# A change to a kernel

A Trainium2 kernel in Tile. Each change is traced through the code before it is run; then its result is given, and at the end why.

## The inputs

From the reference program:

~~~python
D_MODEL = 1024
BATCH = 1
SEQ = 512
DEPTH = 1
HEAD_DIM = 64
POOL_WINDOWS = (2, 4, 8, 16)
POOL_WIDTH = D_MODEL // 4
POOL_GROUP = POOL_WIDTH // len(POOL_WINDOWS)
RWKV_WIDTH = 3 * D_MODEL // 8
RWKV_HEADS = RWKV_WIDTH // HEAD_DIM
DECAY_LORA = 64
ICLR_LORA = 64
GATE_LORA = 128
VRES_LORA = 32
RWKV_GN_EPS = 64e-5
RWKV_COLS = 3 * RWKV_WIDTH + DECAY_LORA + ICLR_LORA + GATE_LORA
MLSTM_WIDTH = D_MODEL - POOL_WIDTH - RWKV_WIDTH
MLSTM_HEADS = MLSTM_WIDTH // HEAD_DIM
MLSTM_CONV = 4
MLSTM_CHUNK = 64
MLSTM_COLS = 4 * MLSTM_WIDTH + 2 * MLSTM_HEADS
D_MIX = POOL_WIDTH + RWKV_WIDTH + MLSTM_WIDTH
D_IN = POOL_WIDTH + RWKV_COLS + MLSTM_COLS
N_EXPERTS = 32
TOP_K = 4
D_FF = D_MODEL
SWIGLU_LIMIT = 7.0
SWIGLU_ALPHA = 1.702
MOE_BLOCK = 256
LN_EPS = 1e-5
DEEPNORM_ALPHA = (2 * DEPTH) ** 0.25
DEEPNORM_BETA = (8 * DEPTH) ** -0.25
kernel_name = 'hybrid_pool_rwkv7_mlstm_moe_deepnorm'
F32 = jnp.float32
~~~

The reference program's inputs, by name, type and shape:

~~~text
x: float32 [1, 512, 1024]
w_in: float32 [1, 1024, 3212]
pool_w: float32 [1, 4, 64, 64]
pool_scale: float32 [1, 256]
rwkv_mu: float32 [1, 1408]
rwkv_w0: float32 [1, 384]
rwkv_w2: float32 [1, 64, 384]
rwkv_a0: float32 [1, 384]
rwkv_a2: float32 [1, 64, 384]
rwkv_g2: float32 [1, 128, 384]
rwkv_kk_scale: float32 [1, 384]
rwkv_ka: float32 [1, 384]
rwkv_rk: float32 [1, 6, 64]
rwkv_lnx_g: float32 [1, 384]
rwkv_lnx_b: float32 [1, 384]
rwkv_v0: float32 [0, 384]
rwkv_v1: float32 [0, 1024, 32]
rwkv_v2: float32 [0, 32, 384]
mlstm_conv_w: float32 [1, 4, 768]
mlstm_conv_b: float32 [1, 768]
mlstm_b_i: float32 [1, 6]
mlstm_b_f: float32 [1, 6]
mlstm_norm_g: float32 [1, 384]
w_out: float32 [1, 1024, 1024]
ln1_g: float32 [1, 1024]
ln1_b: float32 [1, 1024]
router_w: float32 [1, 1024, 32]
router_b: float32 [1, 32]
w_gate_up: float32 [1, 32, 1024, 2048]
b_gate_up: float32 [1, 32, 2048]
w_down: float32 [1, 32, 1024, 1024]
b_down: float32 [1, 32, 1024]
ln2_g: float32 [1, 1024]
ln2_b: float32 [1, 1024]
~~~

## The kernel

This version passes the check below. Parts that the changes do not touch are left out, as marked.

~~~python
import math
from contextlib import ExitStack
import numpy as np
import concourse.bass as bass
import concourse.tile as tile
from concourse import mybir
import concourse._compat as _compat
def _warn_once_fixed(msg, *args, **kwargs):
    kwargs.pop("level", None)
_compat.warn_once_per_call_stack = _warn_once_fixed
_compat.log.warn_once_per_call_stack = _warn_once_fixed
try:
    bass.log.warn_once_per_call_stack = _warn_once_fixed
except Exception:
    pass
F32 = mybir.dt.float32
F32R = mybir.dt.float32r
BF = mybir.dt.bfloat16
I32 = mybir.dt.int32
U32 = mybir.dt.uint32
AF = mybir.ActivationFunctionType
OP = mybir.AluOpType
AX = mybir.AxisListType
PSUM = bass.MemoryType.PSUM
DRAM = bass.MemoryType.DRAM
T, D, NT, NK = 512, 1024, 4, 8
NE, FF = 32, 1024
KAPPA = math.exp(-0.5)
ALPHA = 2.0 ** 0.25
CAP = 96
OB = 104
PADROWS = 128
CONST_W = {}
def _consts():
    P = np.arange(128)
# ... lines 36 to 42 left out
    sel = np.zeros((128, 3, 128))
# ... lines 44 to 56 left out
    cols["iota32"] = np.tile(np.arange(32)[None], (128, 1))
# ... lines 58 to 69 left out
CONSTS, CAT = _consts()
PROWS = [("mu", 11), ("w0", 3), ("a0", 3), ("kks", 3), ("ka", 3), ("rk", 3),
# ... lines 72 to 76 left out
NPR = _n
SLOTS = {"x": (2048, 4), "r": (2048, 10), "t": (2064, 4), "v": (2048, 3)}
WC = 520
class Trunk:
    def __init__(self, ctx, tc, a):
        self.ctx, self.tc, self.nc, self.a = ctx, tc, tc.nc, a
    def setup(self):
        nc, tc, a = self.nc, self.tc, self.a
        self.cp = cp = self.ctx.enter_context(tc.tile_pool(name="const", bufs=1))
        self.dp = self.ctx.enter_context(tc.tile_pool(name="dram", bufs=1, space=DRAM))
        self.ident = cp.tile([128, 128], F32, name="ident")
        nc.scalar.dma_start(self.ident, a["consts"][:, 0:128])
        self.C = cp.tile([128, CONSTS.shape[1] - 128], F32, name="cst")
        nc.scalar.dma_start(self.C, a["consts"][:, 128:])
        self.c = {k: self.C[:, o - 128:o - 128 + n] for k, (o, n) in CAT.items() if k != "ident"}
        self.wd = self.dp.tile([6, T], F32, name="wd")
        self.tab = self.dp.tile([NE * 512, 2], F32, name="tab")
        self.hd = self.dp.tile([T + PADROWS, D], F32, name="hd")
        self.yd = self.dp.tile([T + PADROWS, D], F32, name="yd")
    def params(self):
        nc, a, cp = self.nc, self.a, self.sp
        prow = cp.tile([NPR, 128], F32, name="prow")
        for key, src in (("mu", a["rwkv_mu"]), ("w0", a["rwkv_w0"]), ("a0", a["rwkv_a0"]),
                         ("kks", a["rwkv_kk_scale"]), ("ka", a["rwkv_ka"]), ("rk", a["rwkv_rk"]),
                         ("cw", a["mlstm_conv_w"]), ("cb", a["mlstm_conv_b"]), ("ps", a["pool_scale"])):
# ... lines 102 to 106 left out
        self.pc = cp.tile([128, NPR], F32, name="pcol")
        nc.vector.tensor_copy(self.pc, p[:, :NPR])
        self.omm = cp.tile([128, 11], F32, name="omm")
        nc.vector.tensor_scalar(self.omm, self.col("mu", 0, 11), -1.0, 1.0, OP.mult, OP.add)
        self.half = cp.tile([128, 9], F32, name="half")
        for i, key in enumerate(("w0", "a0", "ka")):
            nc.vector.tensor_scalar(self.half[:, 3 * i:3 * i + 3], self.col(key, 0, 3), 0.5, None, OP.mult)
    def slot(self, tag, name, dt=F32):
        n, bufs = SLOTS[tag]
        return (self.vp if tag == "v" else self.gp).tile([128, n], dt, name=name, tag=tag, bufs=bufs)
    def col(self, key, j, n=1):
        return self.pc[:, PAT[key] + j:PAT[key] + j + n]
    def bank(self, tag="ps"):
        return self.ps.tile([128, 512], F32, name=tag, tag=tag, bufs=4 if tag == "ps" else 2)
    def split(self, src, hi, lo, eng=None):
        nc = self.nc
        nc.scalar.activation(hi, src, AF.Copy)
        return (eng or nc.vector).tensor_tensor(lo, src, hi, OP.subtract)
    def wtiles(self, k, n):
        return [self.wp.tile([128, WC], dt, name=nm, tag=nm, bufs=self.wbufs[nm])[:, :k * n].rearrange("p (k c) -> p k c", k=k)
                for nm, dt in (("wraw", F32), ("whi", F32R), ("wlo", F32R))]
    def bcast(self, t, src, n):
        return self.nc.scalar.dma_start(t, bass.AP(tensor=src.tensor, offset=src.offset, ap=[[0, 128], [1, n]]))
# ... lines 130 to 147 left out
    def load_w(self, c0, n, m, eng=None):
        src = self.a["w_in"].rearrange("(k p) c -> p k c", p=128)
        out = []
        for q in range(0, NK, m):
            raw, hi, lo = self.wtiles(m, n)
            self.nc.sync.dma_start(raw, src[:, q:q + m, c0:c0 + n])
            self.split(raw, hi, lo, eng)
            out += [(hi[:, k], lo[:, k]) for k in range(m)]
        return out
    def inproj_T(self, c0, eng=None):
        nc = self.nc
        w = self.load_w(c0, 128, 4, eng)
        p = self.bank("pi")
        for k in range(NK):
            xh, xl = self.xhi[k // 4][:, k % 4], self.xlo[k // 4][:, k % 4]
            hi, lo = w[k]
            nc.tensor.matmul(p, hi, xh, start=(k == 0), stop=False)
            nc.tensor.matmul(p, hi, xl, start=False, stop=False)
            nc.tensor.matmul(p, lo, xh, start=False, stop=(k == NK - 1))
        return p
# ... lines 168 to 215 left out
    def ml_gates(self):
        nc = self.nc
        raw, hi, lo = self.wtiles(NK, 38)
        src = self.a["w_in"].rearrange("(k p) c -> p k c", p=128)
        bias = self.sp.tile([38, 1], F32, name="gbias")
# ... lines 221 to 234 left out
        m, w, one = (s2[0:6, q * 512:q * 512 + 512] for q in range(3))
        QT = s2[:, 1536:2048]
# ... lines 237 to 244 left out
        nc.scalar.activation(ab, ab, AF.Exp, scale=-1.0)
# ... lines 246 to 263 left out
            nc.tensor.matmul(p[:, 4 * j:4 * j + 4], self.c["sel"][0:6, j * 128:j * 128 + 128], wl, start=True, stop=True)
        self.cdec = self.sp.tile([128, 3, 4], F32, name="cdec")
# ... lines 266 to 269 left out
        self.Q = self.sp.tile([128, 4, 4, 6], F32, name="Q")
        nc.vector.tensor_copy(self.Q, p.rearrange("p (i q r) -> p i q r", i=4, q=4)[:, :, :, 0:6])
    def ml_ready(self):
        nc = self.nc
        self.Cb = [z[:, 1536:1926].rearrange("p (j v) -> p j v", j=3) for z in self.sqk]
        self.CF = self.sV1[:, 1560:1950].rearrange("p (j v) -> p j v", j=3)
        for z in self.sqk:
            nc.gpsimd.memset(z[:, 1536:1926], 0.0)
    def ml_scores(self, i):
# ... lines 279 to 281 left out
        DW = s[:, 0:768].rearrange("p (h t) -> p h t", h=6)
        ke = s[:, 768:1152].rearrange("p (h v) -> p h v", h=6)
        nc.sync.dma_start(DW, bass.AP(tensor=self.wd.tensor, offset=self.wd.offset + i * 128, ap=[[0, 128], [T, 6], [1, 128]]))
# ... lines 285 to 301 left out
    def ml_state(self, i, s, st):
        nc = self.nc
        t = slice(i * 128, i * 128 + 128)
        DW = s[:, 0:768].rearrange("p (h t) -> p h t", h=6)
# ... lines 306 to 341 left out
        yf, dn = s[:, 768:1152], s[:, 1152:1158]
# ... lines 343 to 356 left out
    def rsqrt(self, y, v, t):
        nc = self.nc
        nc.vector.tensor_scalar(y.bitcast(I32), v.bitcast(I32), 1, None, OP.logical_shift_right)
        nc.vector.tensor_scalar(y.bitcast(I32), y.bitcast(I32), -1, 0x5F3759DF, OP.mult, OP.add)
        for _ in range(3):
            nc.vector.scalar_tensor_tensor(t, y, -0.5, y, OP.mult, OP.mult)
            nc.vector.tensor_tensor(t, t, v, OP.mult)
            nc.vector.scalar_tensor_tensor(y, t, 1.5, y, OP.add, OP.mult)
    def head_norm(self, src, dst, eps):
        nc, sm = self.nc, self.sp
        st = sm.tile([128, 6, 6], F32, name="bst", bufs=2)
        mv = sm.tile([128, 6, 2], F32, name="bmv", bufs=2)
        rs = sm.tile([128, 4, 6], F32, name="brs", bufs=2)
# ... lines 370 to 377 left out
    def pool(self):
        nc, c = self.nc, self.c
        s0 = self.slot("v", "pbd")
        bd = s0[:, 0:256].rearrange("p (j c) -> p j c", j=2)
# ... lines 382 to 385 left out
        self.yp = self.sp.tile([128, 512], F32, name="yp")
# ... lines 387 to 410 left out
    def shift_mix(self, p, j, dst):
        nc = self.nc
        nc.scalar.activation(dst, p, AF.Copy, scale=self.omm[:, j:j + 1])
        nc.vector.scalar_tensor_tensor(dst[:, 1:], p[:, :T - 1], self.col("mu", j), dst[:, 1:], OP.mult, OP.add)
    def rwkv_lora(self):
# ... lines 416 to 422 left out
        self.one = self.sp.tile([128, 4, 129], BF, name="one")
# ... lines 424 to 428 left out
        nc.scalar.activation(self.gd, self.gd, AF.Tanh, scale=0.5)
# ... lines 430 to 437 left out
        self.rt = [sv[:, 1536:2048], sb[:, 1536:2048]]
        self.R = []
# ... lines 440 to 447 left out
        self.bon = self.sp.tile([128, NT, 3, 2], F32, name="bon")
        self.bonT = self.sp.tile([128, 512], F32, name="bonT")
        nc.gpsimd.memset(self.bonT, 0.0)
        self.Fs = self.sp.tile([128, 3, NT], F32, name="Fs")
# ... lines 452 to 456 left out
    def rwkv_prep(self, j):
        nc, c = self.nc, self.c
        h = self.half
        def proj(n):
            return self.inproj_T(256 + {"r": 0, "k": 384, "v": 768}[n] + 128 * j, nc.gpsimd if j else None)
# ... lines 462 to 473 left out
        mid = self.sp.tile([128, 4, 1], F32, name="mid", bufs=2)
        nc.vector.tensor_copy(mid, cs[:, :, 64:65])
        nc.vector.tensor_tensor(cs, cs, mid.to_broadcast([128, 4, 129]), OP.subtract)
        nc.scalar.activation(E, cs, AF.Exp, scale=-KAPPA)
        nc.scalar.activation(Ei, cs, AF.Exp, scale=KAPPA)
# ... lines 479 to 484 left out
        nc.scalar.activation(kk, k, AF.Square, scale=self.col("kks", j))
# ... lines 486 to 499 left out
        rt = self.rt[j]
# ... lines 501 to 508 left out
        ktt = s1[:, 1032:1544]
        def flip(src, dst, eng):
            p = self.bank()
            for i in range(NT):
                nc.tensor.transpose(p[:, i * 128:(i + 1) * 128], src[:, i * 128:(i + 1) * 128], self.ident)
            (nc.scalar.activation(dst, p.rearrange("p (i c) -> p i c", i=NT), AF.Copy) if eng else
             nc.vector.tensor_copy(dst, p.rearrange("p (i c) -> p i c", i=NT)))
# ... lines 516 to 530 left out
    def rwkv_scores(self, j):
        nc, c = self.nc, self.c
        at, bt, kt, cj = self.pj[j]
        rt = self.rt[j]
        for i in range(NT):
            ti = slice(i * 128, i * 128 + 128)
            tm = self.sp.tile([128, 2, 2, 128], F32, name="mkv", bufs=2)
# ... lines 538 to 557 left out
    def rwkv_base(self):
# ... lines 559 to 564 left out
        md, xd = (self.dp.tile([128, 24, 32], F32, name=n) for n in ("md", "xd"))
# ... lines 566 to 582 left out
        for q in range(4):
            (nc.scalar if q % 2 else nc.sync).dma_start(quad(xd)[q], xb[24 * q:24 * q + 24])
        nc.sync.dma_start(xtc, xd)
        nc.vector.transpose(sb[:, 1280:2048], sb[:, 512:1280])
        self.base_out = (xtc, xc)
    def after(self, ins, what):
        self.tc.add_manual_dep(ins.ins, what.ins.name, mybir.DependencyInfo(mybir.DependencyClass.NoSync, mybir.DependencyReason.DATA),
                               reason="storage")
    def rwkv_base_out(self):
        nc = self.nc
        xtc, xc = self.base_out
        self.XT, self.X = [], []
        sx = self.slot("x", "X")
        self.after(nc.gpsimd.memset(sx[0:64, :1536], 0.0), self.m_ins)
        self.lnxb = self.w2t
        self.bcast(self.lnxb, self.a["rwkv_lnx_b"], 384)
        for q2 in range(2):
            s1 = self.slot("x", "XT")
            self.after(nc.gpsimd.memset(s1[:, :1536], 0.0), self.m_ins)
            for ii in range(2):
                i = 2 * q2 + ii
                XT = s1[:, ii * 768:ii * 768 + 768].rearrange("p (h t) -> p h t", h=6)
                X = sx[:, i * 384:i * 384 + 384].rearrange("p (h t) -> p h t", h=6)
                for q in range(4):
                    b = slice(32 * q, 32 * q + 32)
                    nc.scalar.activation(XT[b, :, b], xtc[b, 6 * i:6 * i + 6], AF.Copy)
                    if q < 2:
                        nc.vector.tensor_copy(X[b, :, b], xc[b, 6 * i:6 * i + 6])
                self.XT.append(XT)
                self.X.append(X)
        self.yb = sx
        p = self.bank()
        for i in range(NT):
            nc.tensor.transpose(p[:, i * 128:i * 128 + 128], self.bonT[:, i * 128:i * 128 + 128], self.ident)
        nc.scalar.activation(self.bon, p.rearrange("p (i j h) -> p i j h", i=NT, j=4)[:, :, 0:3, 0:2], AF.Copy)
    def rwkv_inv(self, i):
        nc = self.nc
        X, XT, M, R = self.X[i], self.XT[i], self.M[i][0], self.R[i]
        xtc, xc = (z[:, 6 * i:6 * i + 6] for z in self.base_out)
        W = R.rearrange("p h c -> p (h c)").rearrange("p (k h c) -> p k h c", k=2, h=6)
        m = M.rearrange("p h t -> p (h t)")
        AT = m[:, 0:384].rearrange("p (j t) -> p j t", j=3)
        U = m[:, 384:768].rearrange("p (h v) -> p h v", h=6)
        YB = self.yb[:, 384 * i:384 * i + 384].rearrange("p (h v) -> p h v", h=6)
        for b in (0, 64):
            lo, hi = slice(b, b + 32), slice(b + 32, b + 64)
            YA = YB[:, :, 0:32] if b else self.yb[:, 1536 + 256 * (i % 2):1728 + 256 * (i % 2)].rearrange("p (h v) -> p h v", h=6)
# ... lines 630 to 642 left out
        lo, hi = slice(0, 64), slice(64, 128)
# ... lines 644 to 665 left out
    def rwkv_chain(self, i, st, w):
        nc = self.nc
        W, AT, U, _ = w
        yrk = self.M[i][2]
        if i == 0:
            U = W[:, 1]
# ... lines 672 to 691 left out
        py = self.bank()
# ... lines 693 to 717 left out
    def prod3(self, o, x, w, first, last):
        nc = self.nc
        nc.tensor.matmul(o, x[0], w[0], start=first, stop=False)
        nc.tensor.matmul(o, x[0], w[1], start=False, stop=False)
        nc.tensor.matmul(o, x[1], w[0], start=False, stop=last)
# ... lines 723 to 755 left out
    def out_second_weights(self):
# ... lines 757 to 759 left out
        for z in range(2):
            for q, k in enumerate((2, 3, 4)):
                raw = self.wp.tile([128, WC], F32, name="wraw", tag="wraw", bufs=self.wbufs["wraw"])[:, :512]
# ... lines 763 to 768 left out
        for t, n in ((self.lng, "ln1_g"), (self.lnb, "ln1_b")):
            src = self.a[n]
            d = nc.scalar.dma_start(t, bass.AP(tensor=src.tensor, offset=src.offset, ap=[[0, 128], [1, D]]))
            self.after(d, self.gate_ins)
        self.rw = self.sp.tile([128, NK, NE], F32, name="rw")
        nc.scalar.dma_start(self.rw, self.a["router_w"].rearrange("(k p) e -> p k e", p=128))
        self.rb = self.sp.tile([128, NE], F32, name="rb")
        self.bcast(self.rb, self.a["router_b"], NE)
    def layer_norm(self, sm, r, g, b):
        nc = self.nc
        st = sm.tile([128, 2, 6], F32, name="lst", bufs=2)
        mv = sm.tile([128, 8], F32, name="lmv", bufs=2)
        for q in range(2):
            nc.vector.bn_stats(st[:, q], r[:, 512 * q:512 * q + 512])
        nc.vector.bn_aggr(mv[:, 0:2], st)
        nc.vector.tensor_scalar(mv[:, 2:3], mv[:, 1:2], 1e-5, None, OP.add)
        self.rsqrt(mv[:, 3:4], mv[:, 2:3], mv[:, 4:5])
        nc.vector.scalar_tensor_tensor(mv[:, 5:6], mv[:, 0:1], -1.0, mv[:, 3:4], OP.mult, OP.mult)
        for q in range(2):
            c = slice(512 * q, 512 * q + 512)
            nc.scalar.activation(r[:, c], r[:, c], AF.Identity, bias=mv[:, 5:6], scale=mv[:, 3:4])
            nc.vector.tensor_tensor(r[:, c], r[:, c], g[:, c], OP.mult)
            (nc.gpsimd if q else nc.vector).tensor_tensor(r[:, c], r[:, c], b[:, c], OP.add)
    def out_second(self, i, mixr):
        nc, sp, c = self.nc, self.sp, self.c
        mr = [self.wp.tile([128, WC], F32R, name=nm, tag=nm, bufs=self.wbufs[nm])[:, :384].rearrange("p (k t) -> p k t", k=3) for nm in ("whi", "wlo")]
# ... lines 795 to 808 left out
    def out_route(self, i):
        nc, sp, c = self.nc, self.sp, self.c
# ... lines 811 to 814 left out
        ah = s[:, 1024:2048]
        for q in range(2):
            p = self.bank()
            for k in range(4):
                nc.tensor.transpose(p[:, k * 128:k * 128 + 128], r[:, (4 * q + k) * 128:(4 * q + k) * 128 + 128], self.ident)
            nc.scalar.activation(hT[:, 4 * q:4 * q + 4], p.rearrange("p (k t) -> p k t", k=4), AF.Copy)
        nc.scalar.activation(ah, r, AF.Copy, scale=ALPHA)
        nc.scalar.dma_start(self.yd[t], ah)
        p = self.bank()
        for k in range(NK):
            o = 32 * (k % 4)
            nc.tensor.matmul(p[o:o + 32, 0:128], self.rw[:, k], hT[:, k], start=(k < 4), stop=(k >= 4))
        lt = sp.tile([128, 128], F32, name="lt")
        nc.vector.tensor_copy(lt, p[:, 0:128])
        p = self.bank()
        nc.tensor.transpose(p[:, 0:128], lt, self.ident)
        lg = sp.tile([128, NE], F32, name="lg", bufs=2)
        nc.vector.reduce_sum(lg, p[:, 0:128].rearrange("p (c e) -> p e c", c=4), axis=AX.X)
        nc.vector.tensor_tensor(lg, lg, self.rb, OP.add)
        v8 = sp.tile([128, 8], F32, name="v8", bufs=2)
        i8 = sp.tile([128, 8], U32, name="i8", bufs=2)
        nc.vector.max(v8, lg)
        nc.vector.max_index(i8, v8, lg)
        rt = sp.tile([128, 32], F32, name="rt", bufs=2)
        idx, ex, dest = rt[:, 0:4], rt[:, 4:8], rt[:, 8:12]
        pay = rt[:, 16:24].rearrange("p (k c) -> p k c", k=4)
        nm, sm = rt[:, 12:13], rt[:, 13:14]
        nc.vector.tensor_copy(idx, i8[:, 0:4])
        nc.vector.tensor_scalar(nm, v8[:, 0:1], -1.0, None, OP.mult)
        nc.scalar.activation(ex, v8[:, 0:4], AF.Exp, bias=nm, accum_out=sm)
        nc.vector.reciprocal(sm, sm)
        nc.vector.tensor_scalar(pay[:, :, 1], ex, sm, None, OP.mult)
        nc.vector.tensor_copy(pay[:, :, 0], c["tok"][:, i:i + 1].to_broadcast([128, 4]))
        oh = sp.tile([128, 4, NE], F32, name="oh", bufs=2)
        nc.vector.tensor_tensor(oh, c["iota32"].unsqueeze(1).to_broadcast([128, 4, NE]), idx.unsqueeze(2).to_broadcast([128, 4, NE]), OP.is_equal)
        nc.vector.reduce_sum(self.mk[i], oh.rearrange("p k e -> p e k"), axis=AX.X)
        nc.vector.tensor_copy(self.mkb[i], self.mk[i])
        p = self.bank()
        for ii in range(i):
            nc.tensor.matmul(p[:, :NE], self.onesb, self.mkb[ii], start=(ii == 0), stop=False)
        nc.tensor.matmul(p[:, :NE], self.trib, self.mkb[i], start=(i == 0), stop=True)
        nc.vector.tensor_tensor(oh, oh, p[:, :NE].unsqueeze(1).to_broadcast([128, 4, NE]), OP.mult)
        nc.vector.reduce_sum(dest, oh, axis=AX.X)
        nc.vector.scalar_tensor_tensor(dest, idx, 512.0, dest, OP.mult, OP.add)
        di = sp.tile([128, 4], I32, name="di", bufs=2)
        nc.vector.tensor_copy(di, dest)
        for k in range(4):
            st = nc.gpsimd.indirect_dma_start(out=self.tab, out_offset=bass.IndirectOffsetOnAxis(ap=di[:, k:k + 1], axis=0),
                                              in_=pay[:, k], in_offset=None)
            for o in self.tabw:
                self.tc.declare_no_dep(st.ins, o.ins, reason="rows of another slot")
            self.tabw.append(st)
    def routing_setup(self):
        nc, sp, c = self.nc, self.sp, self.c
        self.onesb = sp.tile([128, 128], BF, name="onesb")
        nc.gpsimd.memset(self.onesb, 1.0)
        self.trib = sp.tile([128, 128], BF, name="trib")
        nc.vector.tensor_copy(self.trib, c["mask2"][:, 0:128])
        m = sp.tile([128, NT, NE], F32, name="mk")
        mb = sp.tile([128, NT, NE], BF, name="mkb")
        self.mk = [m[:, i] for i in range(NT)]
        self.mkb = [mb[:, i] for i in range(NT)]
        self.tabw = []
        s = self.slot("t", "tabi")
        v = s[0:NE, 0:1024].rearrange("p (s c) -> p s c", c=2)
        nc.gpsimd.iota(v[:, :, 0], pattern=[[0, 4], [1, 128]], base=T, channel_multiplier=0, allow_small_or_imprecise_dtypes=True)
        nc.gpsimd.memset(v[:, :, 1], 0.0)
        nc.gpsimd.dma_start(self.tab.rearrange("(e s) c -> e (s c)", e=NE), s[0:NE, 0:1024])
        nc.gpsimd.memset(s[:, 1024:2048], 0.0)
        nc.gpsimd.dma_start(self.hd[T:T + PADROWS], s[:, 1024:2048])
        nc.gpsimd.dma_start(self.yd[T:T + PADROWS], s[:, 1024:2048])
    def tables(self):
        nc, sp, cp, c = self.nc, self.sp, self.cp, self.c
        tt = sp.tile([NE, CAP, 2], F32, name="tt")
# ... lines 889 to 898 left out
        self.gidx = cp.tile([CAP, NE], I32, name="gidx")
        self.sidx = cp.tile([128, 2, NE], I32, name="sidx")
        self.gate = cp.tile([128, 2, NE], F32, name="gate")
# ... lines 902 to 909 left out
        self.cnti = cp.tile([128, NE], I32, name="cnti")
        nc.vector.tensor_copy(self.cnti, p[:, :NE])
        mx = sp.tile([128, 1], F32, name="mx")
        nc.vector.reduce_max(mx, p[:, :NE], axis=AX.X)
        self.mxi = cp.tile([128, 1], I32, name="mxi")
        nc.vector.tensor_copy(self.mxi, mx)
    def moe_pools(self, ctx):
        tc = self.tc
        self.nchunk = 0
        self.mw = ctx.enter_context(tc.tile_pool(name="moe", bufs=1, reuse_waits="tile"))
        self.ring = ctx.enter_context(tc.tile_pool(name="ring", bufs=1, reuse_waits="tile"))
        self.mps = ctx.enter_context(tc.tile_pool(name="mps", bufs=1, space=PSUM))
    def moe_biases(self):
        nc, a, mw = self.nc, self.a, self.mw
        raw = mw.tile([128, 2304], F32, name="glu")
        bg, bd = a["b_gate_up"], a["b_down"]
        src = lambda b, o, ap: bass.AP(tensor=b.tensor, offset=b.offset + o, ap=ap)
        for s in range(2):
            r = slice(64 * s, 64 * s + 64)
            for q in range(2):
                nc.scalar.dma_start(raw[r, 512 * q:512 * q + 512], src(bg, 1024 * q, [[2048, NE], [512, 2], [1, 512]]))
            nc.scalar.dma_start(raw[r, 1024:1536], src(bd, 0, [[512, 2 * NE], [1, 512]]))
        for q in range(2):
            nc.scalar.dma_start(raw[:, 1536 + 256 * q:1792 + 256 * q], src(bg, 1024 * q, [[2048, NE], [256, 4], [1, 256]]))
        nc.scalar.dma_start(raw[:, 2048:2304], src(bd, 0, [[256, 4 * NE], [1, 256]]))
        hi = mw.tile([128, 2304], F32R, name="bhi")
        lo = mw.tile([128, 768], F32R, name="blo")
        nc.scalar.activation(hi, raw, AF.Copy)
        nc.vector.tensor_tensor(hi[64:128, 0:1536], raw[64:128, 0:1536], hi[64:128, 0:1536], OP.subtract)
        nc.vector.tensor_tensor(lo, raw[:, 1536:], hi[:, 1536:], OP.subtract)
        self.b0 = [hi[:, 0:512], hi[:, 512:1024], hi[:, 1024:1536]]
        self.b2 = [[hi[:, 1536:2048], lo[:, 0:512]], [hi[:, 2048:2304], lo[:, 512:768]]]
    def chunk(self):
        n = self.nchunk % (18 + self.nring)
        tag = "r" if n < 10 else "t" if n < 14 else "x" if n < 18 else "e"
        self.nchunk += 1
        if tag == "e":
            w = self.ring.tile([128, 2048], F32, name="wc", tag="wc", bufs=self.nring)
        else:
            w = self.slot(tag, "wc")[:, 0:2048]
        return w, (self.m_ins if tag == "r" else self.ring_ins) if self.nchunk <= 18 else None
    def load(self, dst, src, gate):
        i = self.nc.sync.dma_start(dst, src)
        if gate is not None:
            self.after(i, gate)
    def load_gu(self, e):
        out = []
        for k in range(NK):
            w, gate = self.chunk()
            self.load(w, self.a["w_gate_up"][e, k * 128:(k + 1) * 128], gate)
            out.append(w)
        return out
    def load_dn(self, e):
        out = []
        for k in range(0, NK, 2):
            w, gate = self.chunk()
            self.load(w.rearrange("p (k c) -> p k c", k=2), self.a["w_down"][e, k * 128:(k + 2) * 128].rearrange("(k p) c -> p k c", p=128), gate)
            out += [w[:, 0:1024], w[:, 1024:2048]]
        return out
    def expert_gather(self, e):
        x = self.mw.tile([128, D], F32, name="xg", bufs=2)
        self.nc.gpsimd.indirect_dma_start(out=x[0:CAP], out_offset=None, in_=self.hd,
                                          in_offset=bass.IndirectOffsetOnAxis(ap=self.gidx[:, e:e + 1], axis=0))
        return x
    def tbank(self):
        return self.mps.tile([128, 512], F32, name="tr", tag="tr", bufs=3)
    def expert_xT(self, e, x):
        nc = self.nc
        xT = self.mw.tile([128, NK, CAP], F32, name="xT", bufs=2)
        for q in range(2):
            p = self.tbank()
            for k in range(4):
                nc.tensor.transpose(p[:, k * CAP:k * CAP + CAP], x[0:CAP, (4 * q + k) * 128:(4 * q + k) * 128 + 128], self.ident[0:CAP, 0:CAP])
            nc.scalar.activation(xT[:, 4 * q:4 * q + 4], p[:, :4 * CAP].rearrange("p (k t) -> p k t", k=4), AF.Copy)
        sel = self.mw.tile([128, 2, 128], F32R, name="sel", bufs=3)
        nc.vector.tensor_scalar(sel[:, 0], self.c["bsel0"], 2.0 * e, None, OP.is_equal)
        nc.vector.tensor_scalar(sel[:, 1], self.c["bsel2"], 4.0 * e, None, OP.is_equal)
        return xT, sel
    def gu(self, xT, sel):
        p = [self.mps.tile([128, 512], F32, name=f"gu{q}") for q in range(3)]
        mm = self.nc.tensor.matmul
        for q in range(2):
            mm(p[q], sel[:, 0], self.b0[q], start=True, stop=False)
            mm(p[2], sel[:, 1], self.b2[0][q], start=(q == 0), stop=False)
        return p
    def gu_mm(self, p, k, xT, w):
        mm = self.nc.tensor.matmul
        w4 = w.rearrange("p (s c f) -> p c s f", s=2, c=4)
        for q in range(2):
            for h in range(2):
                mm(p[q][64 * h:64 * h + 64], xT[:, k, 0:64], w[:, 1024 * q + 512 * h:1024 * q + 512 * h + 512], start=False, stop=(k == NK - 1))
        for c in range(4):
            mm(p[2][32 * c:32 * c + 32], xT[:, k, 64:96], w4[:, c], start=False, stop=(k == NK - 1))
    def swiglu(self, p):
        nc = self.nc
        t = self.mw.tile([128, 2304], F32, name="glu")
        sg, ln, out = t[:, 0:768], t[:, 768:1536], t[:, 1536:2304]
        for o, n, g, l in ((0, 512, p[0], p[1]), (512, 256, p[2][:, 0:256], p[2][:, 256:512])):
            c = slice(o, o + n)
            nc.vector.tensor_scalar(out[:, c], g, 7.0, None, OP.min)
            nc.scalar.activation(sg[:, c], out[:, c], AF.Sigmoid, scale=1.702)
            nc.vector.tensor_scalar(ln[:, c], l, 7.0, -7.0, OP.min, OP.max)
            nc.vector.scalar_tensor_tensor(out[:, c], ln[:, c], 1.0, out[:, c], OP.add, OP.mult)
            nc.vector.tensor_tensor(out[:, c], out[:, c], sg[:, c], OP.mult)
        return out
    def swiglu_T(self, t):
        nc = self.nc
        aT = self.mw.tile([128, 6, 128], F32, name="aT", bufs=2)
        for z0, n in ((0, 4), (4, 2)):
            p = self.tbank()
            for z in range(n):
                nc.tensor.transpose(p[:, z * 128:z * 128 + 128], t[:, (z0 + z) * 128:(z0 + z) * 128 + 128], self.ident)
            nc.scalar.activation(aT[:, z0:z0 + n], p[:, 0:128 * n].rearrange("p (z t) -> p z t", z=n), AF.Copy)
        return aT
    def dn(self, e, aT, sel, wd):
        nc, mm = self.nc, self.nc.tensor.matmul
        p0 = self.mps.tile([128, 512], F32, name="dn0")
        p2 = self.mps.tile([128, 512], F32, name="dn2")[:, 0:256]
        mm(p0, sel[:, 0], self.b0[2], start=True, stop=False)
        for q in range(2):
            mm(p2, sel[:, 1], self.b2[1][q], start=(q == 0), stop=False)
        for k in range(NK):
            for h in range(2):
                mm(p0[64 * h:64 * h + 64], aT[:, k % 4, 64 * (k // 4):64 * (k // 4) + 64], wd[k][:, 512 * h:512 * h + 512], start=False, stop=(k == NK - 1))
            for c in range(4):
                mm(p2[32 * c:32 * c + 32], aT[:, 4 + k % 2, 32 * (k // 2):32 * (k // 2) + 32], wd[k][:, 256 * c:256 * c + 256], start=False, stop=(k == NK - 1))
        sts = []
        for g, p in enumerate((p0, p2)):
            n = 512 >> g
            o = self.mw.tile([128, n], F32, name=f"eo{g}")
            nc.scalar.activation(o, p, AF.Copy, scale=self.gate[:, g, e:e + 1])
            sts.append(nc.gpsimd.indirect_dma_start(out=self.yd.rearrange("t (c f) -> (t c) f", f=n),
                                                    out_offset=bass.IndirectOffsetOnAxis(ap=self.sidx[:, g, e:e + 1], axis=0),
                                                    in_=o, in_offset=None, compute_op=OP.add))
        self.tc.declare_no_dep(sts[1].ins, sts[0].ins, reason="rows of other slots")
    def experts(self):
        self.moe_biases()
        xs = {0: self.expert_gather(0)}
        xT = {0: self.expert_xT(0, xs[0])}
        xs[1] = self.expert_gather(1)
        wg, pend = self.load_gu(0), None
        for e in range(NE):
            w = wg
            t, sel = xT.pop(e)
            p = self.gu(t, sel)
            for k in range(NK):
                self.gu_mm(p, k, t, w[k])
                if k == 3:
                    if e + 1 < NE:
                        xT[e + 1] = self.expert_xT(e + 1, xs.pop(e + 1))
                        wg = self.load_gu(e + 1)
                    wd = self.load_dn(e)
                    if e + 2 < NE:
                        xs[e + 2] = self.expert_gather(e + 2)
            a = self.swiglu(p)
            if pend:
                self.dn(*pend)
            pend = (e, self.swiglu_T(a), sel, wd)
        self.dn(*pend)
    def overflow(self):
        nc, tc = self.nc, self.tc
        most = nc.values_load(self.mxi[0:1, 0:1], min_val=0, max_val=T)
        with tc.If(most > CAP):
            with ExitStack() as ctx:
                pool = ctx.enter_context(tc.tile_pool(name="ov", bufs=1))
                wp = ctx.enter_context(tc.tile_pool(name="ovw", bufs=4))
                ps = ctx.enter_context(tc.tile_pool(name="ovp", bufs=1, space=PSUM))
                one = pool.tile([1, OB], F32, name="one1")
                nc.vector.memset(one, 1.0)
                with tc.For_i(0, NE, 1) as e:
                    n = nc.values_load(self.cnti[0:1, bass.ds(e, 1)], min_val=0, max_val=T)
                    for b in range((T - CAP) // OB):
                        with tc.If(n > CAP + b * OB):
                            self.overflow_block(pool, wp, ps, one, e, CAP + b * OB)
    def overflow_block(self, pool, wp, ps, one, e, s0):
        nc, a = self.nc, self.a
        de = bass.ds(e, 1)
        tb = pool.tile([OB, 2], F32, name="otb")
        nc.sync.dma_start(tb, self.tab.rearrange("(e s) c -> e s c", e=NE)[de, s0:s0 + OB].rearrange("o s c -> (o s) c"))
        ti = pool.tile([OB, 1], I32, name="oti")
        nc.vector.tensor_copy(ti, tb[:, 0:1])
        x = pool.tile([OB, D], F32, name="ox")
        nc.gpsimd.indirect_dma_start(out=x, out_offset=None, in_=self.hd, in_offset=bass.IndirectOffsetOnAxis(ap=ti[:, 0:1], axis=0))
        bb = pool.tile([1, 3 * D], F32, name="obb")
        nc.sync.dma_start(bb[:, 0:2 * D], a["b_gate_up"][de])
        nc.sync.dma_start(bb[:, 2 * D:], a["b_down"][de])
        def flip(src, name):
            dst = pool.tile([128, NK, OB], F32, name=name)
            for q in range(2):
                p = ps.tile([128, 512], F32, name="otr", tag="otr", bufs=2)
                for k in range(4):
                    nc.tensor.transpose(p[:, k * OB:k * OB + OB], src[:, (4 * q + k) * 128:(4 * q + k) * 128 + 128], self.ident[0:OB, 0:OB])
                nc.vector.tensor_copy(dst[:, 4 * q:4 * q + 4], p[:, :4 * OB].rearrange("p (k t) -> p k t", k=4))
            return dst
        def product(xT, w, n, boff):
            p = [ps.tile([OB, 512], F32, name=f"op{q}") for q in range(n // 512)]
            for k in range(NK):
                wt = wp.tile([128, 2 * D], F32, name="ow")[:, :n]
                nc.sync.dma_start(wt, w[de, k * 128:(k + 1) * 128].rearrange("o p c -> (o p) c"))
                for q in range(n // 512):
                    nc.tensor.matmul(p[q], xT[:, k], wt[:, 512 * q:512 * q + 512], start=(k == 0), stop=False)
            for q in range(n // 512):
                nc.tensor.matmul(p[q], one, bb[:, boff + 512 * q:boff + 512 * q + 512], start=False, stop=True)
            return p
        p = product(flip(x, "oxT"), a["w_gate_up"], 2 * D, 0)
        act = pool.tile([OB, D], F32, name="oact")
        sg = pool.tile([OB, 512], F32, name="osg")
        ln = pool.tile([OB, 512], F32, name="oln")
# ... lines 1118 to 1124 left out
        p = product(flip(act, "oaT"), a["w_down"], D, 2 * D)
        o = pool.tile([OB, D], F32, name="oo")
# ... lines 1127 to 1130 left out
    def tail(self, out):
        nc, tc, a = self.nc, self.tc, self.a
        with tc.tile_pool(name="tail", bufs=1, reuse_waits="tile") as tp:
            g = tp.tile([128, D], F32, name="g2")
            b = tp.tile([128, D], F32, name="b2")
            self.bcast(g, a["ln2_g"], D)
            self.bcast(b, a["ln2_b"], D)
            for i in range(NT):
                t = slice(i * 128, i * 128 + 128)
                r = tp.tile([128, D], F32, name="yt", bufs=4)
# ... lines 1141 to 1143 left out
def trunk(tc, a, out):
    nc = tc.nc
    with ExitStack() as ctx:
# ... lines 1147 to 1149 left out
        with ExitStack() as c0:
            t.gp = c0.enter_context(tc.tile_pool(name="gp", bufs=1))
            with ExitStack() as c1:
                t.sp = c1.enter_context(tc.tile_pool(name="small", bufs=1))
                t.wp = c1.enter_context(tc.tile_pool(name="wp", bufs=1))
                t.vp = c1.enter_context(tc.tile_pool(name="vp", bufs=1))
                t.ps = c1.enter_context(tc.tile_pool(name="psum", bufs=1, space=PSUM))
# ... lines 1157 to 1202 left out
NAMES = ['x', 'w_in', 'pool_w', 'pool_scale', 'rwkv_mu', 'rwkv_w0', 'rwkv_w2', 'rwkv_a0', 'rwkv_a2', 'rwkv_g2',
# ... lines 1204 to 1206 left out
def kernel(**inputs):
    import concourse.bacc as bacc
    from concourse.bass_utils import run_bass_kernel_spmd
    nc = bacc.Bacc("TRN2", target_bir_lowering=False, num_devices=1)
    arrays = {n: np.ascontiguousarray(np.asarray(inputs[n])[0]) for n in NAMES}
    arrays["consts"] = CONSTS
    args = {n: nc.dram_tensor(n, a.shape, mybir.dt.from_np(a.dtype), kind="ExternalInput").ap() for n, a in arrays.items()}
    out = nc.dram_tensor("out", (T, D), F32, kind="ExternalOutput").ap()
    with tile.TileContext(nc) as tc:
        trunk(tc, args, out)
    r = run_bass_kernel_spmd(nc, [arrays], core_ids=[0])
    return r.results[0]["out"].reshape(1, T, D)
~~~

## The check

Each version is built for the chip and then run in the instruction-level simulator with its race detector on. The run must end, and the outputs must be finite and agree with the reference within bounds. A version can fail by a data race, a semaphore race, a deadlock, NaN or inf, wrong values, a read of memory that it has not written, or a refusal by the build. The simulator fills memory that was never written with NaN and refuses most reads of bytes that still belong to an earlier tile. Tile gives a tile its slot at its first write; tiles of one tag take their slots in the order in which the code first writes them, while other ready work may be reordered; a deadlock over slots is found when the kernel is built.

## Change 1, to the kernel above

~~~diff
--- before.py
+++ after.py
@@ -534,7 +534,7 @@
         rt = self.rt[j]
         for i in range(NT):
             ti = slice(i * 128, i * 128 + 128)
-            tm = self.sp.tile([128, 2, 2, 128], F32, name="mkv", bufs=2)
+            tm = self.sp.tile([128, 2, 2, 128], F32, name="mkv", tag="mkv", bufs=2)
             mab, mrb, yrk, _ = self.M[i]
             for hh in range(2):
                 hd = 2 * j + hh
@@ -585,8 +585,8 @@
         nc.sync.dma_start(xtc, xd)
         nc.vector.transpose(sb[:, 1280:2048], sb[:, 512:1280])
         self.base_out = (xtc, xc)
-    def after(self, ins, what):
-        self.tc.add_manual_dep(ins.ins, what.ins.name, mybir.DependencyInfo(mybir.DependencyClass.NoSync, mybir.DependencyReason.DATA),
+    def after(self, ins, what, how=mybir.DependencyClass.NoSync):
+        self.tc.add_manual_dep(ins.ins, what.ins.name, mybir.DependencyInfo(how, mybir.DependencyReason.DATA),
                                reason="storage")
     def rwkv_base_out(self):
         nc = self.nc
@@ -772,6 +772,9 @@
             self.after(d, self.gate_ins)
         self.rw = self.sp.tile([128, NK, NE], F32, name="rw")
         nc.scalar.dma_start(self.rw, self.a["router_w"].rearrange("(k p) e -> p k e", p=128))
+        self.bdn = self.sp.tile([128, 256], F32, name="bdn")
+        b = self.a["b_down"]
+        nc.scalar.dma_start(self.bdn, bass.AP(tensor=b.tensor, offset=b.offset, ap=[[256, 4], [D, NE], [1, 256]]))
         self.rb = self.sp.tile([128, NE], F32, name="rb")
         self.bcast(self.rb, self.a["router_b"], NE)
     def layer_norm(self, sm, r, g, b):
@@ -818,13 +821,12 @@
             for k in range(4):
                 nc.tensor.transpose(p[:, k * 128:k * 128 + 128], r[:, (4 * q + k) * 128:(4 * q + k) * 128 + 128], self.ident)
             nc.scalar.activation(hT[:, 4 * q:4 * q + 4], p.rearrange("p (k t) -> p k t", k=4), AF.Copy)
-        nc.scalar.activation(ah, r, AF.Copy, scale=ALPHA)
-        nc.scalar.dma_start(self.yd[t], ah)
         p = self.bank()
         for k in range(NK):
             o = 32 * (k % 4)
             nc.tensor.matmul(p[o:o + 32, 0:128], self.rw[:, k], hT[:, k], start=(k < 4), stop=(k >= 4))
-        lt = sp.tile([128, 128], F32, name="lt")
+        z = sp.tile([128, 2, 2, 128], F32, name="mkv", tag="mkv", bufs=2).rearrange("p a b c -> p (a b) c")
+        lt, oh, ge = z[:, 0], *(z[:, q].rearrange("p (k e) -> p k e", k=4) for q in (1, 2))
         nc.vector.tensor_copy(lt, p[:, 0:128])
         p = self.bank()
         nc.tensor.transpose(p[:, 0:128], lt, self.ident)
@@ -835,7 +837,7 @@
         i8 = sp.tile([128, 8], U32, name="i8", bufs=2)
         nc.vector.max(v8, lg)
         nc.vector.max_index(i8, v8, lg)
-        rt = sp.tile([128, 32], F32, name="rt", bufs=2)
+        rt = sp.tile([128, 32], F32, name="rt", bufs=4)
         idx, ex, dest = rt[:, 0:4], rt[:, 4:8], rt[:, 8:12]
         pay = rt[:, 16:24].rearrange("p (k c) -> p k c", k=4)
         nm, sm = rt[:, 12:13], rt[:, 13:14]
@@ -845,10 +847,10 @@
         nc.vector.reciprocal(sm, sm)
         nc.vector.tensor_scalar(pay[:, :, 1], ex, sm, None, OP.mult)
         nc.vector.tensor_copy(pay[:, :, 0], c["tok"][:, i:i + 1].to_broadcast([128, 4]))
-        oh = sp.tile([128, 4, NE], F32, name="oh", bufs=2)
         nc.vector.tensor_tensor(oh, c["iota32"].unsqueeze(1).to_broadcast([128, 4, NE]), idx.unsqueeze(2).to_broadcast([128, 4, NE]), OP.is_equal)
         nc.vector.reduce_sum(self.mk[i], oh.rearrange("p k e -> p e k"), axis=AX.X)
         nc.vector.tensor_copy(self.mkb[i], self.mk[i])
+        nc.gpsimd.tensor_tensor(ge, oh, pay[:, :, 1].unsqueeze(2).to_broadcast([128, 4, NE]), OP.mult)
         p = self.bank()
         for ii in range(i):
             nc.tensor.matmul(p[:, :NE], self.onesb, self.mkb[ii], start=(ii == 0), stop=False)
@@ -856,7 +858,7 @@
         nc.vector.tensor_tensor(oh, oh, p[:, :NE].unsqueeze(1).to_broadcast([128, 4, NE]), OP.mult)
         nc.vector.reduce_sum(dest, oh, axis=AX.X)
         nc.vector.scalar_tensor_tensor(dest, idx, 512.0, dest, OP.mult, OP.add)
-        di = sp.tile([128, 4], I32, name="di", bufs=2)
+        di = sp.tile([128, 4], I32, name="di", bufs=4)
         nc.vector.tensor_copy(di, dest)
         for k in range(4):
             st = nc.gpsimd.indirect_dma_start(out=self.tab, out_offset=bass.IndirectOffsetOnAxis(ap=di[:, k:k + 1], axis=0),
@@ -864,6 +866,16 @@
             for o in self.tabw:
                 self.tc.declare_no_dep(st.ins, o.ins, reason="rows of another slot")
             self.tabw.append(st)
+        nc.vector.reduce_sum(lt[:, 0:NE], ge.rearrange("p k e -> p e k"), axis=AX.X)
+        nc.vector.tensor_copy(ge, lt[:, 0:NE].unsqueeze(1).to_broadcast([128, 4, NE]))
+        p = self.bank()
+        nc.tensor.transpose(p[:, 0:128], z[:, 2], self.ident)
+        nc.scalar.activation(lt, p[:, 0:128], AF.Copy)
+        for q in range(4):
+            p, k, f = self.bank(), slice(32 * q, 32 * q + 32), slice(256 * q, 256 * q + 256)
+            nc.tensor.matmul(p[:, 0:256], lt[k], self.bdn[k], start=True, stop=True)
+            nc.vector.scalar_tensor_tensor(ah[:, f], r[:, f], ALPHA, p[:, 0:256], OP.mult, OP.add)
+        nc.scalar.dma_start(self.yd[t], ah)
     def routing_setup(self):
         nc, sp, c = self.nc, self.sp, self.c
         self.onesb = sp.tile([128, 128], BF, name="onesb")
@@ -920,25 +932,20 @@
         self.ring = ctx.enter_context(tc.tile_pool(name="ring", bufs=1, reuse_waits="tile"))
         self.mps = ctx.enter_context(tc.tile_pool(name="mps", bufs=1, space=PSUM))
     def moe_biases(self):
-        nc, a, mw = self.nc, self.a, self.mw
+        nc, mw, b = self.nc, self.mw, self.a["b_gate_up"]
         raw = mw.tile([128, 2304], F32, name="glu")
-        bg, bd = a["b_gate_up"], a["b_down"]
-        src = lambda b, o, ap: bass.AP(tensor=b.tensor, offset=b.offset + o, ap=ap)
-        for s in range(2):
-            r = slice(64 * s, 64 * s + 64)
-            for q in range(2):
-                nc.scalar.dma_start(raw[r, 512 * q:512 * q + 512], src(bg, 1024 * q, [[2048, NE], [512, 2], [1, 512]]))
-            nc.scalar.dma_start(raw[r, 1024:1536], src(bd, 0, [[512, 2 * NE], [1, 512]]))
+        src = lambda q, w: bass.AP(tensor=b.tensor, offset=b.offset + 1024 * q, ap=[[2048, NE], [w, 1024 // w], [1, w]])
         for q in range(2):
-            nc.scalar.dma_start(raw[:, 1536 + 256 * q:1792 + 256 * q], src(bg, 1024 * q, [[2048, NE], [256, 4], [1, 256]]))
-        nc.scalar.dma_start(raw[:, 2048:2304], src(bd, 0, [[256, 4 * NE], [1, 256]]))
-        hi = mw.tile([128, 2304], F32R, name="bhi")
-        lo = mw.tile([128, 768], F32R, name="blo")
-        nc.scalar.activation(hi, raw, AF.Copy)
-        nc.vector.tensor_tensor(hi[64:128, 0:1536], raw[64:128, 0:1536], hi[64:128, 0:1536], OP.subtract)
-        nc.vector.tensor_tensor(lo, raw[:, 1536:], hi[:, 1536:], OP.subtract)
-        self.b0 = [hi[:, 0:512], hi[:, 512:1024], hi[:, 1024:1536]]
-        self.b2 = [[hi[:, 1536:2048], lo[:, 0:512]], [hi[:, 2048:2304], lo[:, 512:768]]]
+            for s in range(2):
+                nc.scalar.dma_start(raw[64 * s:64 * s + 64, 512 * q:512 * q + 512], src(q, 512))
+            nc.scalar.dma_start(raw[:, 1024 + 256 * q:1280 + 256 * q], src(q, 256))
+        hi = mw.tile([128, 1536], F32R, name="bhi")
+        lo = mw.tile([128, 512], F32R, name="blo")
+        nc.scalar.activation(hi, raw[:, 0:1536], AF.Copy)
+        nc.vector.tensor_tensor(hi[64:128, 0:1024], raw[64:128, 0:1024], hi[64:128, 0:1024], OP.subtract)
+        nc.vector.tensor_tensor(lo, raw[:, 1024:1536], hi[:, 1024:1536], OP.subtract)
+        self.b0 = [hi[:, 0:512], hi[:, 512:1024]]
+        self.b2 = [hi[:, 1024:1536], lo]
     def chunk(self):
         n = self.nchunk % (18 + self.nring)
         tag = "r" if n < 10 else "t" if n < 14 else "x" if n < 18 else "e"
@@ -981,7 +988,7 @@
             for k in range(4):
                 nc.tensor.transpose(p[:, k * CAP:k * CAP + CAP], x[0:CAP, (4 * q + k) * 128:(4 * q + k) * 128 + 128], self.ident[0:CAP, 0:CAP])
             nc.scalar.activation(xT[:, 4 * q:4 * q + 4], p[:, :4 * CAP].rearrange("p (k t) -> p k t", k=4), AF.Copy)
-        sel = self.mw.tile([128, 2, 128], F32R, name="sel", bufs=3)
+        sel = self.mw.tile([128, 2, 128], F32R, name="sel", bufs=2)
         nc.vector.tensor_scalar(sel[:, 0], self.c["bsel0"], 2.0 * e, None, OP.is_equal)
         nc.vector.tensor_scalar(sel[:, 1], self.c["bsel2"], 4.0 * e, None, OP.is_equal)
         return xT, sel
@@ -990,16 +997,20 @@
         mm = self.nc.tensor.matmul
         for q in range(2):
             mm(p[q], sel[:, 0], self.b0[q], start=True, stop=False)
-            mm(p[2], sel[:, 1], self.b2[0][q], start=(q == 0), stop=False)
+            mm(p[2], sel[:, 1], self.b2[q], start=(q == 0), stop=False)
         return p
     def gu_mm(self, p, k, xT, w):
         mm = self.nc.tensor.matmul
         w4 = w.rearrange("p (s c f) -> p c s f", s=2, c=4)
-        for q in range(2):
-            for h in range(2):
-                mm(p[q][64 * h:64 * h + 64], xT[:, k, 0:64], w[:, 1024 * q + 512 * h:1024 * q + 512 * h + 512], start=False, stop=(k == NK - 1))
-        for c in range(4):
-            mm(p[2][32 * c:32 * c + 32], xT[:, k, 64:96], w4[:, c], start=False, stop=(k == NK - 1))
+        def low():
+            for q in range(2):
+                for h in range(2):
+                    mm(p[q][64 * h:64 * h + 64], xT[:, k, 0:64], w[:, 1024 * q + 512 * h:1024 * q + 512 * h + 512], start=False, stop=(k == NK - 1))
+        def high():
+            for c in range(4):
+                mm(p[2][32 * c:32 * c + 32], xT[:, k, 64:96], w4[:, c], start=False, stop=(k == NK - 1))
+        for f in ((high, low) if k % 2 else (low, high)):
+            f()
     def swiglu(self, p):
         nc = self.nc
         t = self.mw.tile([128, 2304], F32, name="glu")
@@ -1021,18 +1032,19 @@
                 nc.tensor.transpose(p[:, z * 128:z * 128 + 128], t[:, (z0 + z) * 128:(z0 + z) * 128 + 128], self.ident)
             nc.scalar.activation(aT[:, z0:z0 + n], p[:, 0:128 * n].rearrange("p (z t) -> p z t", z=n), AF.Copy)
         return aT
-    def dn(self, e, aT, sel, wd):
+    def dn(self, e, aT, wd):
         nc, mm = self.nc, self.nc.tensor.matmul
         p0 = self.mps.tile([128, 512], F32, name="dn0")
         p2 = self.mps.tile([128, 512], F32, name="dn2")[:, 0:256]
-        mm(p0, sel[:, 0], self.b0[2], start=True, stop=False)
-        for q in range(2):
-            mm(p2, sel[:, 1], self.b2[1][q], start=(q == 0), stop=False)
         for k in range(NK):
-            for h in range(2):
-                mm(p0[64 * h:64 * h + 64], aT[:, k % 4, 64 * (k // 4):64 * (k // 4) + 64], wd[k][:, 512 * h:512 * h + 512], start=False, stop=(k == NK - 1))
-            for c in range(4):
-                mm(p2[32 * c:32 * c + 32], aT[:, 4 + k % 2, 32 * (k // 2):32 * (k // 2) + 32], wd[k][:, 256 * c:256 * c + 256], start=False, stop=(k == NK - 1))
+            def low():
+                for h in range(2):
+                    mm(p0[64 * h:64 * h + 64], aT[:, k % 4, 64 * (k // 4):64 * (k // 4) + 64], wd[k][:, 512 * h:512 * h + 512], start=(k == 0), stop=(k == NK - 1))
+            def high():
+                for c in range(4):
+                    mm(p2[32 * c:32 * c + 32], aT[:, 4 + k % 2, 32 * (k // 2):32 * (k // 2) + 32], wd[k][:, 256 * c:256 * c + 256], start=(k == 0), stop=(k == NK - 1))
+            for f in ((high, low) if k % 2 else (low, high)):
+                f()
         sts = []
         for g, p in enumerate((p0, p2)):
             n = 512 >> g
@@ -1042,12 +1054,15 @@
                                                     out_offset=bass.IndirectOffsetOnAxis(ap=self.sidx[:, g, e:e + 1], axis=0),
                                                     in_=o, in_offset=None, compute_op=OP.add))
         self.tc.declare_no_dep(sts[1].ins, sts[0].ins, reason="rows of other slots")
+        if self.added is not None:
+            self.after(sts[1], self.added, mybir.DependencyClass.Sync)
+        self.added = sts[0]
     def experts(self):
         self.moe_biases()
         xs = {0: self.expert_gather(0)}
         xT = {0: self.expert_xT(0, xs[0])}
         xs[1] = self.expert_gather(1)
-        wg, pend = self.load_gu(0), None
+        wg, pend, self.added = self.load_gu(0), None, None
         for e in range(NE):
             w = wg
             t, sel = xT.pop(e)
@@ -1064,7 +1079,7 @@
             a = self.swiglu(p)
             if pend:
                 self.dn(*pend)
-            pend = (e, self.swiglu_T(a), sel, wd)
+            pend = (e, self.swiglu_T(a), wd)
         self.dn(*pend)
     def overflow(self):
         nc, tc = self.nc, self.tc
@@ -1090,9 +1105,8 @@
         nc.vector.tensor_copy(ti, tb[:, 0:1])
         x = pool.tile([OB, D], F32, name="ox")
         nc.gpsimd.indirect_dma_start(out=x, out_offset=None, in_=self.hd, in_offset=bass.IndirectOffsetOnAxis(ap=ti[:, 0:1], axis=0))
-        bb = pool.tile([1, 3 * D], F32, name="obb")
-        nc.sync.dma_start(bb[:, 0:2 * D], a["b_gate_up"][de])
-        nc.sync.dma_start(bb[:, 2 * D:], a["b_down"][de])
+        bb = pool.tile([1, 2 * D], F32, name="obb")
+        nc.sync.dma_start(bb, a["b_gate_up"][de])
         def flip(src, name):
             dst = pool.tile([128, NK, OB], F32, name=name)
             for q in range(2):
@@ -1101,17 +1115,18 @@
                     nc.tensor.transpose(p[:, k * OB:k * OB + OB], src[:, (4 * q + k) * 128:(4 * q + k) * 128 + 128], self.ident[0:OB, 0:OB])
                 nc.vector.tensor_copy(dst[:, 4 * q:4 * q + 4], p[:, :4 * OB].rearrange("p (k t) -> p k t", k=4))
             return dst
-        def product(xT, w, n, boff):
+        def product(xT, w, n, b):
             p = [ps.tile([OB, 512], F32, name=f"op{q}") for q in range(n // 512)]
             for k in range(NK):
                 wt = wp.tile([128, 2 * D], F32, name="ow")[:, :n]
                 nc.sync.dma_start(wt, w[de, k * 128:(k + 1) * 128].rearrange("o p c -> (o p) c"))
                 for q in range(n // 512):
-                    nc.tensor.matmul(p[q], xT[:, k], wt[:, 512 * q:512 * q + 512], start=(k == 0), stop=False)
-            for q in range(n // 512):
-                nc.tensor.matmul(p[q], one, bb[:, boff + 512 * q:boff + 512 * q + 512], start=False, stop=True)
+                    nc.tensor.matmul(p[q], xT[:, k], wt[:, 512 * q:512 * q + 512], start=(k == 0), stop=(b is None and k == NK - 1))
+            if b is not None:
+                for q in range(n // 512):
+                    nc.tensor.matmul(p[q], one, b[:, 512 * q:512 * q + 512], start=False, stop=True)
             return p
-        p = product(flip(x, "oxT"), a["w_gate_up"], 2 * D, 0)
+        p = product(flip(x, "oxT"), a["w_gate_up"], 2 * D, bb)
         act = pool.tile([OB, D], F32, name="oact")
         sg = pool.tile([OB, 512], F32, name="osg")
         ln = pool.tile([OB, 512], F32, name="oln")
@@ -1122,7 +1137,7 @@
             nc.vector.tensor_scalar(ln, p[2 + q], 7.0, -7.0, OP.min, OP.max)
             nc.vector.scalar_tensor_tensor(ln, ln, 1.0, t, OP.add, OP.mult)
             nc.vector.tensor_tensor(t, ln, sg, OP.mult)
-        p = product(flip(act, "oaT"), a["w_down"], D, 2 * D)
+        p = product(flip(act, "oaT"), a["w_down"], D, None)
         o = pool.tile([OB, D], F32, name="oo")
         for q in range(2):
             nc.vector.tensor_scalar(o[:, 512 * q:512 * q + 512], p[q], tb[:, 1:2], None, OP.mult)
~~~

### Trace

1. Hunks in order.
- a. `rwkv_scores`: `tm` gets explicit `tag="mkv"`, bufs 2.
- b. `after` gains `how`, default NoSync.
- c. `out_second_weights`: new `bdn` [128,256] fp32 in `sp`, DMA from `b_down`.
- d. `out_route`: early `ah`/`yd[t]` store removed; `lt`, `oh`, `ge` become views of one "mkv" tile `z`; `rt`, `di` bufs 2→4; `ge` on GpSimd; new transpose, four matmuls with `lt[k]`, `bdn[k]`, each in `self.bank()`; `ah` and the `yd[t]` store moved last.
- e. `moe_biases`: `b_down` dropped; `hi` 1536, `lo` 512 columns; `b0`, `b2` reshaped.
- f. `sel` bufs 3→2; `gu` reads `b2[q]`; `gu_mm` alternates low/high.
- g. `dn`: no bias matmuls, `start=(k == 0)`; Sync edge from `sts[1]` to the previous `sts[0]`; `sel` leaves `pend`.
- h. Overflow: `bb` 2·D wide, down product without bias.

2. Hunks a, b. The default tag is the name, so `tm` keeps its two slots. `z` has the same shape, 2048 B per partition. Existing `after` calls pass NoSync as before.

3. Space in `sp`. Added: `bdn` 1024 B, `rt` 2×128 B, `di` 2×16 B before padding. Removed: `lt` 512 B, `oh` 2×512 B. The net is about zero. The MoE pool shrinks.

4. `bdn` layout. The source `[[256,4],[D,NE],[1,256]]` visits (q,e,f) at 256q+1024e+f. The largest offset is 768+31744+255 = 32767, inside 32×1024. Partition 32q+e holds `b_down[e, 256q:256q+256]`. All 128 partitions are written. The call order in `trunk` is left out; `rw` beside it has the same writer and reader functions.

5. Who writes the views of `z` before they are read?
- `lt = z[:,0]`: `tensor_copy(lt, p[:, 0:128])`, then read by the transpose.
- `oh = z[:,1]`: the `is_equal`.
- `ge = z[:,2]`: GpSimd, from `oh` and `pay[:, :, 1]`, both in SBUF, so no PSUM operand. `pay[:, :, 1]` is written earlier by `tensor_scalar`.
- `z[:,3]` is never touched.
The GpSimd read of `oh` precedes VectorE's in-place `oh *= p`. That is a write-after-read on one tile, which Tile tracks. `ge` therefore sees the one-hot values.

6. Arithmetic of the bias. `reduce_sum(lt[:, 0:NE], ge "p e k")` gives G[t,e], the gate of token t for expert e. The copy into `ge` repeats it: `z[t,2,32k+e]` = G[t,e]. After the transpose and `activation(lt, ...)`, `lt[32q+e, t]` = G[t,e] for q = 0..3. The matmul `lt[k].T @ bdn[k]` gives Σ_e G[t,e]·b_down[e, 256q+f], shape [128,256]. Then `ah[:, f] = r[:, f]*ALPHA + p` has one PSUM input. The old path added gate×bias per expert, so the sum is equal. The overflow path drops its down bias as well, so nothing is counted twice.

7. Row tiles. q = 0..3 use K = 32 at partitions 0, 32, 64, 96; `lt[k]` and `bdn[k]` start at the same partition. The Trainium skill's "TensorE: Matmul & The Clock Gate" lists 0/32/64/96 as tile positions taken from the operands' start partitions, so q = 3 at 96 is a listed one. The Trainium skill's "PSUM — Partial Sum Buffer" warns that two row tiles must not write one bank at once. Could they? Each q calls `self.bank()`, a separate tile of tag "ps" with 4 slots. Live tiles hold different banks. A slot reused after release waits for the `scalar_tensor_tensor` that read it. Neighbouring matmuls of other token tiles write their own tiles too. No shared bank.

8. Slot deadlock on "mkv"? Tile 0 and 1 take the two slots; tile 2 waits for the release of `z` 0, whose last reader is the q = 3 matmul. That chain needs "ps" banks in code order: transposes, router, `lt` transpose, prefix, new transpose, four products, each released by a reader in the same call. It needs nothing from tile 1 or later. A `tm` tile still alive at routing time would depend on the omitted `rwkv_scores` lines and `trunk`, which are left out.

9. `yd[t]` store. It now comes after the `tab` scatters and touches different DRAM. All four `ah[:, f]` quarters are written before `dma_start(self.yd[t], ah)`. The expert scatters write the same tile `yd`, so Tile orders them after. Whether `r` and `ah` overlap depends on lines 811 to 814, left out; the old code wrote `ah` from `r` likewise, and the new op reads and writes the same quarter `f`.

10. `moe_biases`. `src(q,512)` = [[2048,32],[512,2],[1,512]], 64 rows, as before. `src(q,256)` = [[2048,32],[256,4],[1,256]], 128 rows, into columns 1024..1279 and 1280..1535. Columns 0..1023 are filled on both halves by s = 0, 1. `activation(hi, raw[:, 0:1536])` reads only written columns; 1536..2303 stay unread. `b2 = [hi[:,1024:1536], lo]` equals the old `b2[0]` pair, both 512 wide against `p[2]`.

11. `sel` with two slots. sel(0) is made before the loop. At e = 0, `gu` reads it, and sel(1) is made at k = 3. At e = 1, `gu` reads sel(1), and sel(2) needs the slot of sel(0), whose only readers were in `gu` at e = 0, since `dn` no longer takes it. At e = 30 sel(31) replaces sel(29). Two suffice.

12. `gu_mm` order. All matmuls have `start=False` behind the full-bank bias matmul. Per region the k order is unchanged, and low and high use different tiles.

13. `dn` start flags. At k = 0, `p0[0:64]` clears bits on quadrants 0–1 and `p0[64:128]` on quadrants 2–3. `p2[32c:32c+32]` clears quadrant c only. The PSUM page states that the zero region is bank × written quadrants and that groups in different quadrants are independent. k = 1..7 accumulate; k = 7 stops. Every partition read by `activation(o, p, ...)` has been written.

14. Scatter ordering. `declare_no_dep(sts[1], sts[0])` remains for one expert. A token may sit in slot <64 for expert e−1 and slot ≥64 for expert e, so `sts[1]`(e) and `sts[0]`(e−1) can hit one row. The new Sync edge orders that pair and points backward in program order, so it forms no cycle. `self.added` is set to None before the first `dn`. No wait is removed: the deleted bias matmuls only read `sel` and the biases, and the first matmul into `p0`/`p2` still waits for the slot release.

15. Overflow. Gate/up: eight matmuls, then the bias with `stop=True`. Down: `b is None`, so `stop` falls on k = 7. `bb` is fully loaded.

16. Weighing. No fault certain on any schedule was found. The riskiest new access is the four row-tile matmuls, closed by `p, k, f = self.bank(), ...` giving each its own bank. Remaining doubt lies in the builder's acceptance of the partition-96 operand and the manual Sync edge, and in "mkv" sharing in omitted lines. The forecast is a pass.

Verdict before the run: it passes the check (chance of passing: 77 in 100).

### Result

The version passed the check.

## Why change 1 passed

A near version failed with a data race:

~~~text
RaceCondition: Single-core race (core 0)
READ(yd_67) without proper synchronization with prior op WRITE(yd_67) that updates DMASW4_49 to 64, but this READ only waited on DMASW4_49 >= 48. Both are SDMA packets (numbered per (queue, engine) ring, over the whole run, in the order their producers registered them): prior is packet #28 on SWDGE queue 0 (qPoolDynamic) engine 6; current is packet #30 on SWDGE queue 0 (qPoolDynamic) engine 2: different SDMA engines of one queue, and nothing but a waited semaphore orders packets across engines. Remedy: wait the earlier DMA's semaphore before issuing the later one, or keep every packet of one d [cut]
[cut]
~~~

From that version to this one:

~~~diff
--- before.py
+++ after.py
@@ -586,6 +586,6 @@
         nc.vector.transpose(sb[:, 1280:2048], sb[:, 512:1280])
         self.base_out = (xtc, xc)
-    def after(self, ins, what):
-        self.tc.add_manual_dep(ins.ins, what.ins.name, mybir.DependencyInfo(mybir.DependencyClass.NoSync, mybir.DependencyReason.DATA),
+    def after(self, ins, what, how=mybir.DependencyClass.NoSync):
+        self.tc.add_manual_dep(ins.ins, what.ins.name, mybir.DependencyInfo(how, mybir.DependencyReason.DATA),
                                reason="storage")
     def rwkv_base_out(self):
@@ -1055,4 +1055,7 @@
                                                     in_=o, in_offset=None, compute_op=OP.add))
         self.tc.declare_no_dep(sts[1].ins, sts[0].ins, reason="rows of other slots")
+        if self.added is not None:
+            self.after(sts[1], self.added, mybir.DependencyClass.Sync)
+        self.added = sts[0]
     def experts(self):
         self.moe_biases()
@@ -1060,5 +1063,5 @@
         xT = {0: self.expert_xT(0, xs[0])}
         xs[1] = self.expert_gather(1)
-        wg, pend = self.load_gu(0), None
+        wg, pend, self.added = self.load_gu(0), None, None
         for e in range(NE):
             w = wg
~~~

The easiest place to break was the pair of accumulating scatters into `yd` in `dn`. `declare_no_dep(sts[1].ins, sts[0].ins, ...)` is sound within one expert, but a token's row can be hit by `sts[0]` of expert e−1 and by `sts[1]` of expert e. The lines that order them are `self.after(sts[1], self.added, mybir.DependencyClass.Sync)` and `self.added = sts[0]`.

The near version lacks only that edge and its plumbing. It raced: a READ of `yd_67` waited on `DMASW4_49 >= 48` while the prior WRITE raises it to 64, one DMA's 16 short, packet #30 on engine 2 against #28 on engine 6. The message, as far as it is printed, names no instruction; the pair is likely `sts[1]`(e) against `sts[0]`(e−1). The rule stands in the message and in the Trainium skill's "DMA: Bandwidth & Descriptors": an accumulate reads its destination and writes later, and only a waited semaphore orders DMAs across engines.

The kernel before the change has the same `declare_no_dep` and no such edge. Its `dn` differed in the bias matmuls through `sel` and a fixed low-then-high order; which difference from the changed kernel kept the pair apart is not shown (not run). The pass settles nothing about the chip.

The trace in hindsight. Step 14 decided it: it named the cross-expert pair `sts[1]`(e), `sts[0]`(e−1) and the Sync edge. It did not say whether the changed kernel would race without the edge; the near run shows that it does. Its "No wait is removed" looks only at the deleted bias matmuls: the kernel before passed with no edge and the near version raced, so the other hunks lost an ordering that the edge restores. Step 16 ranked the row-tile matmuls as riskiest and listed the edge as a build doubt.

Steps 4, 8 and 9 rested on left-out lines (`trunk`, `rwkv_scores`, part of `out_route`); step 14's slot ranges rest on `tables`, left out. The result settles, for build and simulator, the partition-96 operand, the manual Sync edge, "mkv" sharing and two slots for `sel`.

To carry over. Where `declare_no_dep` frees two accumulating DMAs of one loop trip and a change alters the work that feeds them, list each pair across neighbouring trips that can hit the same rows and find the semaphore wait for each pair.
